# A change to a kernel

A Trainium2 kernel in raw Bass. Each change is traced through the code before it is run; then its result is given, and at the end why.

## The inputs

From the reference program:

~~~python
D_MODEL = 1024
BATCH = 1
SEQ = 256
DEPTH = 2
D_POOL = D_MODEL // 2
POOL_WINDOWS = (2, 4, 8, 16)
N_POOL_GROUPS = len(POOL_WINDOWS)
POOL_GROUP = D_POOL // N_POOL_GROUPS
D_ATTN = D_MODEL // 2
HEAD_DIM = 64
N_HEADS = D_ATTN // HEAD_DIM
DILATED_PATTERNS = ((128, 1), (512, 4), (2048, 16))
Q_BLOCK = 128
D_IN = D_POOL + 3 * D_ATTN
D_FF = 2816
N_EXPERTS = 8
TOP_K = 2
D_FF_EXPERT = 3584
EPS = 1e-6
N_DENSE = (DEPTH + 1) // 2
N_MOE = DEPTH // 2
D_MIX = D_MODEL
N_HEADS_A = 4
N_HEADS_B = 4
N_HEADS_C = D_MIX // HEAD_DIM - N_HEADS_A - N_HEADS_B
ROPE_DIM = HEAD_DIM // 4
ROPE_THETA = 500000.0
MOBA_BLOCK = 256
MOBA_TOPK = 3
DSA_TOPK = 256
IDX_HEADS = 8
IDX_DIM = 64
N_MOD = 9
RMS_EPS = 1e-6
NEG = -1e30
D_IN_2 = sum(SPLIT_SIZES)
_drawn_inputs = setup_inputs
def setup_inputs(seed=0):
    out = dict(first_inputs(seed))
    for name, value in second_inputs(seed + 1).items():
        if name != "x":
            out[name + "_2"] = value
    return out
def setup_inputs(seed=0):
    import zlib
    import numpy as np
    out = dict(_drawn_inputs(seed))
    spreads = {}
    factors = {'b_ada_2': 2.671, 'norm_g_2': 2.771, 'qk_g_2': 8.0, 'out_g_2': 4.263}
    for name, (base, spread) in spreads.items():
        noise = np.random.default_rng([zlib.crc32(name.encode()), seed]).standard_normal(out[name].shape)
        drawn = base * np.exp(spread * noise) if base else spread * noise
        out[name] = __import__('jax').numpy.asarray(drawn.astype(out[name].dtype))
    for name, factor in factors.items():
        out[name] = (out[name] * factor).astype(out[name].dtype)
    return out
~~~

## The kernel

This version passes the check below. Parts that the changes do not touch are left out, as marked.

~~~python
from contextlib import ExitStack
import concourse.bass as bass
import numpy as np
from concourse import mybir
P = 128
T = 256
D = 1024
KB = D // P
TT = T // P
D_FF = 2816
D_FFX = 3584
NE = 8
# ... lines 13 to 30 left out
IN_TILES = ([("f", i) for i in range(IN1_F)] + [("v", i) for i in range(len(IN1_V))],
            [("f", i) for i in range(5)] + [("v", 0), ("f", 5), ("f", 6), ("v", 1), ("v", 2)])
IN_COLS = IN1_V, IN2_V
INDEX_JOBS = {18: (0, 1), 19: (2, 3), 20: (4, 5), 21: (6, 7), 22: (8, 9, 10, 11), 23: (12, 13, 14, 15)}
ROPE_JOBS = {11: (0, 1), 14: (2,), 16: (3,), 17: (4,), 18: (5,), 19: (6,)}
SPREAD_JOBS = {12: (0, 1), 15: (2, 3)}
OUTP = -(-KB // FB)
FF = D_FF // P
FX = D_FFX // P
ADA_PER = 2 * MODB // 4
ADA_SLOTS = 4
ADA_FFN = (0, 2, 3, 4)
MOD_BATCH = {5: 1, 6: 2, 7: 2, 8: 3, 9: 4, 10: 4}
STREAM = [IN1, OUTP, FF, IN1, OUTP, NE * FX] + [FF, IN2, OUTP, FF] * 2
STARTS = [sum(STREAM[:i]) for i in range(len(STREAM) + 1)]
N_TILES = STARTS[-1]
IN_STAGE = (0, 3, 7, 11)
FFN_STAGE = (2, 5, 6, 9, 10, 13)
MOE_STAGE = 5
HEADS = {0: 0, 1: 2, 2: 3, 5: 6, 6: 7, 7: 9, 8: 10, 9: 11, 10: 13}
HEAD_AT = {n: i for i, n in enumerate(HEADS)}
SECOND_AT = {n: i for i, n in enumerate(n for n in HEADS if HEADS[n] in FFN_STAGE)}
# ... lines 53 to 58 stand in the diff
SPLIT_INPUTS = ["n0", "c0", "n1", "n2", "c1", "n5", "n6", "c2", "n7", "n8", "n9", "c3", "n10"]
Y_STAGE = (1, 2, 4, 5, 6, 8, 9, 10, 12, 13)
CONST = {}
_at = 0
for _n, _w in (("ident", P), ("headsel", KB * 16), ("spread", KB * P), ("rot", P), ("after", P),
               ("cmask0", P), ("cmask1", T),
               ("lmult0", P), ("lmult1", T), ("strict", T + P), ("cos", T), ("sin", T),
               ("invcnt", 4 * 16), ("iota", NE), ("slots", CAP)):
    CONST[_n] = (_at, _w)
    _at += _w
N_CONST = _at
VEC = {}
_at = 0
for _n, _w in (("norm_mix", 2 * KB), ("norm_ffn", 2 * KB), ("final", KB), ("cat_g", 2 * KB),
               ("norm_g", 6 * KB), ("out_g", 2 * KB), ("qk_g", 8), ("b_ada", 2 * MODB), ("eps", 1)):
    VEC[_n] = (_at, _w)
    _at += _w
N_VEC = _at
EPS_AT = VEC["eps"][0]
def build(nc, x_in, wstream, astream, crow, wpool, wrouter, vectors, consts, out):
    fp32 = mybir.dt.float32
    fp32r = mybir.dt.float32r
# ... lines 81 to 84 left out
    with ctx:
# ... lines 86 to 99 left out
        branch = sb("branch", [P, 3 * 4 * (16 + T)])
        upad, *win = (branch[:, i * 4 * (16 + T):(i + 1) * 4 * (16 + T)]
                      .rearrange("p (g t) -> p g t", g=4) for i in range(3))
        vtok = sb("vtok", [P, TT, 1032])
        sm = sb("sm", [P, 4, T])
        st_l = [sq[:, 4 * i:4 * i + 3, :].rearrange("p k t -> p (k t)")[:, j * (T + P):(j + 1) * (T + P)]
                for i in range(2) for j in range(2)]
        sm2 = (sm, sq[:, 4:8, :])
        pT = sb("pT", [P, 4, TT, P])
        small = sb("small", [P, 64])
        rope_t = branch[:, 0:4 * T].rearrange("p (i b t) -> p i b t", i=2, b=2)
        cat_sq = branch[:, 0:KB * T].rearrange("p (k t) -> p k t", k=KB)
        relu_l = branch[:, 4 * T:12 * T].rearrange("p (b t) -> p b t", b=8)
        select = (sb("select0", [P, P]), sq[:, 3, :])
        top8 = sb("top8", [P, 8])
        st_d = branch[:, 0:2 * 4 * (T + P)].rearrange("p (b i t) -> p b i t", b=2, i=4)
        norm_s = pT[:, 0:2, :, :].rearrange("p a k t -> p a (k t)")
        sg, hid = sm[:, 0:2, :], sm[:, 2:4, :]
        hid_hi = sb("hid_hi", [P, 2, T], fp32r)
        hid_lo = sb("hid_lo", [P, 2, T], fp32r)
        ytok = proj[:, 0:2 * NE, :].rearrange("p (t j k) c -> p t j (k c)", t=TT, j=2)
        diag, gate = proj[:, 2 * NE, :], proj[:, 2 * NE + 1, :]
        place, gplace = (sq[:, i, :].rearrange("p (t c) -> p t c", t=TT) for i in range(2))
# ... lines 123 to 129 stand in the diff
        htok = vtok[:, :, 0:D]
        up_hi, up_lo = w_hi[:, :, 0:2 * D], w_lo[:, :, 0:2 * D]
        he_hi, he_lo = (w[:, :, 2 * D:3 * D].rearrange("p b (k c) -> p b k c", k=KB) for w in (w_hi, w_lo))
        ye = pT[:, :, :, :].rearrange("p a t c -> p (a t c)")
        wd_hi, wd_lo = (a.rearrange("p (b d) t -> p b (d t)", b=2) for a in (a_hi, a_lo))
        rt = sb("rt", [P, 12, TT, NE])
        wide = ctx.enter_context(nc.sbuf_tensor("wide", [P, 1], mybir.dt.int32))
        slot_of = ctx.enter_context(nc.sbuf_tensor("slot_of", [P, 2, TT], mybir.dt.int32))
        slot_rows = nc.dram_tensor("slot_rows", (NE * CAP, D), fp32).ap()
        slot_out = nc.dram_tensor("slot_out", (NE * CAP, D), fp32).ap()
        mod = sb("mod", [P, 2, MODB])
        mod_all = mod[:, :, :].rearrange("p l b -> p (l b)")
        gs = sb("gs", [P, 6, KB])
        qkg = sb("qkg", [P, 8])
        both = sb("both", [P, 3 * KB + 1])
        hg = sb("hg", [P, 6, KB])
        ones = sb("ones", [P, P])
        cst = sb("cst", [P, N_CONST])
        vec = sb("vec", [P, N_VEC])
        wp = proj[:, 16:20, :].rearrange("p (g h) (i f) -> p (g h i) f", g=4, i=2)
        wr = sb("wr", [P, KB, NE])
        def C(name):
# ... lines 152 to 156 left out
        ps = ctx.enter_context(nc.psum_tensor("ps", [P, 8, 512], fp32))
# ... lines 158 to 173 left out
        const_set = sem("const_set")
# ... lines 175 to 188 left out
        norm_root = sem("norm_root")
# ... lines 190 to 224 left out
        zero_rows = sem("zero_rows")
# ... lines 226 to 234 left out
        ht_ready = sem("ht_ready")
        ht_copied = sem("ht_copied")
# ... lines 237 to 318 left out
        UNITS = []
# ... lines 320 to 327 left out
        def unit_tile(m, u):
            i, _, _, last = UNITS[m // 2][u]
# ... lines 330 to 346 left out
        def head_part(n, half):
            if HEADS[n] in FFN_STAGE:
                return slice(half * D, (half + 1) * D)
            cut = UP if n else TILE // 2
            return slice(half * cut, cut + half * (TILE - cut))
        def norm_at(n):
            return n - (n > 4)
# ... lines 354 to 369 left out
        def _(sp):
# ... lines 371 to 394 left out
        def _(pool):
            nc.gpsimd.memset(ones[:, :], 1.0).then_inc(const_set, 1)
            nc.gpsimd.memset(win[0][:, :, 0:16], 0.0).then_inc(const_set, 1)
            nc.gpsimd.memset(win[1][:, :, 0:16], 0.0).then_inc(const_set, 1)
            nc.gpsimd.memset(upad[:, :, 0:16], 0.0).then_inc(const_set, 1)
            pool.wait_ge(const_set, 4)
            def row():
                pool.dma_start(silu_row, crow).then_inc(crow_in, 16)
            def norm(n):
                for i in range(3):
                    pool.wait_ge(sq_ready, KB * norm_at(n) + 2 * i + 2)
# ... lines 406 to 456 left out
            def zero_slots():
                nc.gpsimd.memset(zeros, 0.0).then_inc(zero_set, 1)
                pool.wait_ge(zero_set, 1)
                for e in range(1, NE):
                    pool.dma_start(slot_rows[e * CAP:(e + 1) * CAP, :], zeros[0:CAP, :]).then_inc(zero_rows, 16)
                pool.dma_start(slot_out[(NE - 1) * CAP:NE * CAP, :], zeros[0:CAP, :]).then_inc(zero_rows, 16)
            def zero_outputs():
                pool.wait_ge(zero_rows, 16 * NE)
                pool.dma_start(slot_out[0:(NE - 1) * CAP, :], slot_rows[CAP:NE * CAP, :]).then_inc(zero_outs, 16)
            def token_rows():
                pool.wait_ge(slots_ready, 2)
                pool.wait_ge(ht_copied, 4)
                pool.wait_ge(zero_outs, 16)
                for j in range(2):
                    for tt in range(TT):
                        nc.gpsimd.indirect_dma_start(
                            slot_rows[:, :], bass.IndirectOffsetOnAxis(ap=slot_of[:, j, tt:tt + 1], axis=0),
                            htok[:, tt, :], None).then_inc(rows_out, 16)
                pool.wait_ge(rows_out, 16 * 4)
                pool.wait_ge(ye_out, ALL_IN * (NE - 1))
                for tt in range(TT):
                    for j in range(2):
                        nc.gpsimd.indirect_dma_start(
                            ytok[:, tt, j, :], None, slot_out[:, :],
# ... lines 481 to 492 stand in the diff
            windows(1)
            norm(3)
            token_rows()
            norm(5)
            pool.wait_ge(x_ready, KB * 4)
            row()
            ada_first(1)
            ada_rest(1)
            norm(6)
            ropes(2)
            sticks(2)
            pool.wait_ge(as_ready, KB * (SPLIT_INPUTS.index("c2") + 1))
            row()
            ada_first(2)
            norm(7)
            ada_rest(2)
            ada_first(3)
            norm(8)
            ada_rest(3)
            norm(9)
            ropes(3)
            sticks(3)
# ... lines 515 to 520 stand in the diff
                stage, at = HEADS[n], head_part(n, half)
                q = SPLITS[stage]
                act.wait_ge(tile_in[STARTS[stage] % NS], 16 * (STARTS[stage] // NS + 1))
                if q >= 2 and unused:
                    act.wait_ge(split_used, q - 1)
                nc.scalar.activation(w_hi[:, q % 2, at], ring[:, STARTS[stage] % NS, at], ACT.Copy)\
                    .then_inc(head_hi, 1)
            def inverse_root(dst, log, squares, eps, scale=1.0):
                after(act, "act", nc.scalar.activation(log, squares, ACT.Ln, scale=scale, bias=eps))
# ... lines 530 to 536 stand in the diff
                    head(n, 1)
                if n == 5:
                    act.wait_ge(both_roots, 1)
                for k in range(KB):
                    if n:
                        act.wait_ge(x_ready, KB * (n - 1 - (n == 5)) + k + 1)
                    nc.scalar.activation(sq[:, k, :], xT[:, k, :], ACT.Square,
                                         scale=both[:, KB + k:KB + k + 1] if n == 5 else D ** -0.5)\
                        .then_inc(sq_ready, 1)
                if early and HEADS[n] not in FFN_STAGE:
# ... lines 547 to 552 stand in the diff
                if n == 3:
                    act.wait_ge(both_squares, 1)
                    after(act, "act", nc.scalar.activation(both[:, KB:2 * KB], both[:, 0:KB], ACT.Ln))
                    nc.scalar.activation(both[:, KB:2 * KB], both[:, KB:2 * KB], ACT.Exp, scale=0.5)\
# ... lines 557 to 563 stand in the diff
                    split_input(f"n{n}", hT, h_ready, KB * n)
                elif n >= 5:
                    for k in range(KB):
                        act.wait_ge(normed, KB * (n - 5) + k + 1)
                        if k == 0:
                            act.wait_ge(mod_done, MOD_BATCH[n])
                        shift = mod[:, (n - 5) // 3, 3 * ((n - 5) % 3) * KB + k:
                                    3 * ((n - 5) % 3) * KB + k + 1]
                        nc.scalar.activation(a_hi[:, k, :], sq[:, k, :], ACT.Identity, bias=shift)\
                            .then_inc(ah_ready, 1)
                        if n == 5:
                            nc.scalar.activation(hT[:, k, :], xT[:, k, :], ACT.Square).then_inc(final_sq, 1)
                if n in HEADS:
                    stage = HEADS[n]
                    if stage in FFN_STAGE:
                        second(n, 1).then_inc(hi_ready, 1)
                    else:
                        hi_tile(stage, 1)
            def second(n, half):
                stage, at = HEADS[n], slice(half * D, (half + 1) * D)
                r, q = (STARTS[stage] + 1) % NS, (SPLITS[stage] + 1) % 2
                act.wait_ge(split_used, SPLITS[stage])
# ... lines 586 to 691 left out
                else:
                    inverse_root(sq[0:16, 0, :], sq[0:16, 0, :], SS[0:16, 0:T], vec[0:16, EPS_AT:EPS_AT + 1])\
                        .then_inc(root_ready, 1)
            def second_root(m):
                act.wait_ge(css_ready, 2 * m + 2)
                if m < 2:
                    inverse_root(proj[:, 15, :], proj[:, 15, :], ps[:, 7, 0:T], V("eps"), 1.0 / 512)\
                        .then_inc(cat_root, 1)
                else:
                    inverse_root(sq[0:16, 1, :], sq[0:16, 1, :], SS[0:16, T:2 * T], vec[0:16, EPS_AT:EPS_AT + 1])\
                        .then_inc(root_ready, 1)
            def cat_hi(m, part):
                for p in part:
                    k = CAT_ORDER[m // 2][p]
                    act.wait_ge(cat_ready, KB * m + p + 1)
                    nc.scalar.activation(a_hi[:, k, :], cat[:, k, :], ACT.Copy).then_inc(ah_ready, 1)
            def cat_norm(m):
                cat_hi(m, range(4, CAT_FIRST[m // 2]))
                second_root(m)
                cat_hi(m, range(CAT_FIRST[m // 2], KB))
                if m < 2:
# ... lines 713 to 718 stand in the diff
                        in_copies(m, first=14)
                        for j in range(2):
                            act.wait_ge(z_ready, 2 * m + j + 1)
                            nc.scalar.activation(cat[:, 2 * j:2 * j + 2, :],
                                                 ps[:, 6 + j, :].rearrange("p (b t) -> p b t", b=2),
                                                 ACT.Copy).then_inc(z_copied, 1)
                    if i == 1:
                        act.wait_ge(z_copied, 2 * (m + 1))
                        nc.scalar.activation(sq[:, 0:4, :], cat[:, 0:4, :], ACT.Square).then_inc(csq_ready, 1)
                    if i in (1, 2, 3):
                        hi_half(IN_STAGE[m] + 1, (i - 1) // 2, (i - 1) % 2)
                    if i == 4:
                        cat_hi(m, range(4))
                softmax_units(m, 4, between)
                cat_norm(m)
            def mixer2(m):
                in_copies(m)
                for h in range(10):
                    n = 8 * (m - 2) + h
                    if h < 8:
                        act.wait_ge(zt_ready, n + 1)
# ... lines 740 to 771 left out
            def ffn(f, n):
                base, stage = chunks_before(f), FFN_STAGE[f]
                q0, i0 = SPLITS[stage], STARTS[stage]
                def chunk(c, r=0, last=False):
# ... lines 776 to 782 left out
                    if last and f in NORM_AFTER:
                        act.wait_ge(gu_ready, base + c)
                        for half in range(2 if HEADS[NORM_AFTER[f]] in FFN_STAGE else 1):
                            head(NORM_AFTER[f], half, unused=False)
# ... lines 787 to 794 left out
                    nc.scalar.activation(sm[:, c % 2::2, :], gu[:, :, T:2 * T], ACT.Copy).then_inc(gu_copied, 1)
                    if f == 2 and c == 0:
                        act.wait_ge(final_ss, 1)
                        inverse_root(norm_s[:, 0, :], norm_s[:, 0, :], ps[:, FINAL_BANK, 0:T], V("eps"), 1.0 / D)\
# ... lines 799 to 810 left out
            def up_hi_half(n, r, half):
                s, n_in = moe_tile(n)
                act.wait_ge(tile_in[s], r * (16 * FX // NS) + n_in)
                nc.scalar.activation(up_hi[:, n % 2, half * D:(half + 1) * D], ring[:, s, half * D:(half + 1) * D],
# ... lines 815 to 824 left out
            def moe_wide():
                for _ in range(PIECES * (NE - 1)):
# ... lines 827 to 927 left out
        def _(dve):
            dve.wait_ge(x_loaded, 16 * 2)
            dve.wait_ge(const_set, 4)
            def head(n, half):
                at = head_part(n, half)
                r, q = STARTS[HEADS[n]] % NS, SPLITS[HEADS[n]] % 2
                dve.wait_ge(head_hi, 2 * HEAD_AT[n] + half + 1)
                nc.vector.tensor_tensor(w_lo[:, q, at], ring[:, r, at], w_hi[:, q, at], ALU.subtract)\
                    .then_inc(head_lo, 1)
            def norm(n):
                if n >= 5:
                    s_at = lambda k: 3 * ((n - 5) % 3) * KB + k
                    e = SPLIT_INPUTS.index(f"n{n}")
                elif n < 3:
                    e = SPLIT_INPUTS.index(f"n{n}")
                if n == 5:
                    head(n, 0)
                    head(n, 1)
                if n in (2, 6, 9):
                    head(n, 1)
                if n in SECOND_AT:
                    stage = HEADS[n]
                    dve.wait_ge(second_hi, SECOND_AT[n] + 1)
# ... lines 951 to 959 stand in the diff
                        nc.vector.scalar_tensor_tensor(hT[:, k, :], xT[:, k, :], g, norm_s[:, 1, :],
                                                       ALU.mult, ALU.mult).then_inc(h_ready, 1)
                    else:
                        by = both[:, 2 * KB + k:2 * KB + k + 1] if n == 5 else gs[:, n - 5, k:k + 1]
                        nc.vector.scalar_tensor_tensor(sq[:, k, :], xT[:, k, :], by, norm_s[:, 1, :],
                                                       ALU.mult, ALU.mult).then_inc(normed, 1)
                def rest(k):
                    dve.wait_ge(ah_ready, KB * e + k + 1)
                    if n >= 5:
                        dve.wait_ge(normed, KB * (n - 5) + k + 1)
                        at = s_at(k)
                        nc.vector.scalar_tensor_tensor(
                            a_lo[:, k, :], sq[:, k, :], mod[:, (n - 5) // 3, at:at + 1], a_hi[:, k, :],
                            ALU.add, ALU.subtract).then_inc(as_ready, 1)
                    else:
                        dve.wait_ge(h_ready, KB * n + k + 1)
                        nc.vector.tensor_tensor(a_lo[:, k, :], hT[:, k, :], a_hi[:, k, :],
                                                ALU.subtract).then_inc(as_ready, 1)
                if n == 3:
                    for k in range(KB):
                        scaled(k)
                else:
                    scaled(0)
                    for k in range(1, KB):
                        scaled(k)
                        rest(k - 1)
                        if n == 0 and k == 4:
                            head(0, 1)
                    rest(KB - 1)
                if n in HEADS:
                    stage = HEADS[n]
                    dve.wait_ge(head_lo, 2 * HEAD_AT[n] + 2)
                    if stage in FFN_STAGE:
                        dve.sem_inc(split_ready, 1)
                        lo(stage, 1, D, UP, 2 * SPLITS[stage] + 1, False)
# ... lines 995 to 1010 left out
            def residual(r, gate=None, early=None):
                for k in range(KB):
                    if early and k == 6:
                        head(early, 0)
                        head(early, 1)
# ... lines 1016 to 1069 left out
                                            ALU.subtract).then_inc(as_ready, 1)
                if m < 2:
                    dve.wait_ge(cat_root, 2 * m + 1)
                for p in range(first):
                    scaled(p)
                if m < 2:
                    lo_outproj(m, 1, 0)
                for p in range(first):
                    rest(p)
                if m < 2:
                    dve.wait_ge(cat_root, 2 * m + 2)
                scaled(first)
                for p in range(first + 1, KB):
                    scaled(p)
                    rest(p - 1)
                rest(KB - 1)
                if m < 2:
                    lo_outproj(m, 1, 1)
                lo_tiles(IN_STAGE[m] + 1, range(2, OUTP))
            def lo_outproj(m, j, h):
                stage = IN_STAGE[m] + 1
                lo(stage, j, h * TILE // 2, (h + 1) * TILE // 2, 2 * (SPLITS[stage] + j) + h, h == 1)
# ... lines 1092 to 1098 stand in the diff
            def mixer2(m):
                l = m - 2
                tiles = STREAM[IN_STAGE[m]]
                def qk_scaled(blocks):
                    for b in blocks:
                        dve.wait_ge(spread_ready, KB * l + b // 2 + 1)
                        nc.vector.scalar_tensor_tensor(proj[:, b, :], proj[:, b, :],
                                                       qkg[:, 4 * l + b // 2:4 * l + b // 2 + 1],
                                                       ps[:, 4 + b // 2 % 2, (b % 2) * T:(b % 2 + 1) * T],
                                                       ALU.mult, ALU.mult).then_inc(qk_ready, 1)
                def roped(i):
                    b, w = PAIRS[i]
                    n = len(PAIRS) * l + i
                    dve.wait_ge(rot_ready, n + 1)
                    if n >= 2:
                        dve.wait_ge(rope_ready, n - 1)
                    term = rope_t[:, i % 2, 0:w, :]
                    after(dve, "dve", nc.vector.tensor_tensor(
                        term, ps[:, 7 - i % 2, 0:w * T].rearrange("p (b t) -> p b t", t=T),
                        C("sin").unsqueeze(1).broadcast_to([P, w, T]), ALU.mult))
                    dve.wait_ge(cos_ready, n + 1)
                    nc.vector.tensor_tensor(proj[:, b:b + w, :], proj[:, b:b + w, :], term, ALU.add)\
# ... lines 1121 to 1133 left out
                def take_eight(i):
                    dve.wait_ge(ir_used, 16 * l + 8 * (i // 8) + 8)
                    sc = select[i // 8][:, 0:P * (i // 8 + 1)]
                    after(dve, "dve", nc.vector.max(top8[:, :], sc))
                    after(dve, "dve", nc.vector.match_replace(sc, top8[:, :], sc, TAKEN))
# ... lines 1139 to 1158 left out
                take_eight(0)
# ... lines 1160 to 1162 left out
                for i in range(1, 6):
                    take_eight(i)
                for h in range(2):
                    lo_outproj(m, 0, h)
                for i in range(6, 9):
                    take_eight(i)
                def softplus(h):
                    n = 8 * l + h
                    dve.wait_ge(l_ready, n + 1)
                    if n >= 2:
                        dve.wait_ge(spm_ready, n - 1)
                        dve.wait_ge(a_exp, n - 1)
                    z = ps[:, stick_bank(n), 0:T + P]
                    after(dve, "dve", nc.vector.scalar_tensor_tensor(
                        st_d[:, n % 2, 0, :], z, 0.0, st_l[n % 4], ALU.max, ALU.add))
                    nc.vector.tensor_tensor(st_d[:, n % 2, 1, :], st_d[:, n % 2, 0, :], z,
                                            ALU.subtract).then_inc(sp_ready, 1)
                def exponent(h):
                    g = 8 * l + h
                    dve.wait_ge(af_ready, g + 1)
                    dve.wait_ge(sp_ready, g + 1)
                    nc.vector.tensor_tensor(st_d[:, g % 2, 1, :], st_d[:, g % 2, 1, :],
                                            ps[:, 2 + g % 2, 0:T + P], ALU.add).then_inc(arg_ready, 1)
# ... lines 1186 to 1195 stand in the diff
                        return
                    for tt in range(TT):
                        sc = select[tt][:, 0:P * (tt + 1)]
                        after(dve, "dve", nc.vector.tensor_scalar(sc, sc, 2 * NEG * 1e7, -NEG,
                                                                  ALU.is_le, ALU.mult))
                        after(dve, "dve", nc.vector.scalar_tensor_tensor(sc, sc, NEG, C(f"cmask{tt}"),
                                                                         ALU.add, ALU.add))
                softmax_units(m, [C("cmask0"), C("cmask1"), select[0][:, :], select[1]], meanwhile)
                cat_norm(m)
            def ffn(f, n):
                base, stage = chunks_before(f), FFN_STAGE[f]
                q0, i0 = SPLITS[stage], STARTS[stage]
                def ada_block(i, n_in, at):
                    dve.wait_ge(ada_in[i % ADA_SLOTS], n_in + 16 * (i // ADA_SLOTS + 1))
                    w = ada_w[:, i % ADA_SLOTS, :]
                    nc.vector.scalar_tensor_tensor(w, w, 1.0, silu_row, ALU.mult, ALU.mult,
                                                   accum_out=at).then_inc(ada_used, 1)
                def chunk(c, r=0, last=False, blocks=()):
                    b = c % 2
                    if c and not last:
                        n_part = 2 * q0 + up_part(c + 1)
# ... lines 1217 to 1221 left out
                    if last and f in NORM_AFTER:
                        for half in range(2 if HEADS[NORM_AFTER[f]] in FFN_STAGE else 1):
                            head(NORM_AFTER[f], half)
# ... lines 1225 to 1236 left out
                    nc.vector.tensor_tensor(sm[:, b::2, :], sm[:, b::2, :], gu[:, :, 0:T], ALU.add)\
# ... lines 1238 to 1265 left out
            def both_norms():
                g = V("final", 0, KB)
                after(dve, "dve", nc.vector.tensor_tensor(both[:, 0:KB], g, g, ALU.mult))
                nc.vector.tensor_scalar(both[:, 0:KB], both[:, 0:KB], EPS, 1.0 / D, ALU.add, ALU.mult)\
# ... lines 1270 to 1279 left out
            def up_lo_half(n, r, half):
                s, _ = moe_tile(n)
                dve.wait_ge(xup_hi, r * (2 * FX) + (2 * n + half + 1))
                at = slice(half * D, (half + 1) * D)
                nc.vector.tensor_tensor(up_lo[:, n % 2, at], ring[:, s, at], up_hi[:, n % 2, at],
                                        ALU.subtract).then_inc(xup_lo, 1)
            def down_lo(n, r, signal):
                s, _ = moe_tile(n)
# ... lines 1288 to 1492 left out
            ffn(0, FF)
            residual(1)
            norm(2)
            both_norms()
            mixer1(1)
            residual(2)
            norm(3)
            router()
            moe()
            for l in range(2):
                norm(5 + 3 * l)
                ffn(2 + 2 * l, FF)
                if l == 0:
                    dve.wait_ge(x_ready, KB * 5)
                residual(4 + 3 * l, 3 * l)
                norm(6 + 3 * l)
                mixer2(2 + l)
                residual(5 + 3 * l, 3 * l + 1, early=7 + 3 * l)
                norm(7 + 3 * l)
                ffn(3 + 2 * l, FF)
                residual(6 + 3 * l, 3 * l + 2)
# ... lines 1514 to 1521 stand in the diff
                return mm(o, stationary[1], moving[0], start=False, stop=stop, skip_group_check=True)
            def parts(stage, i, a, b):
                q = (SPLITS[stage] + i) % 2
                return w_hi[:, q, a:b], w_lo[:, q, a:b]
            def wait_half(stage, i, k):
                if k % (KB // 2) == 0:
                    pe.wait_ge(split_ready, 2 * (SPLITS[stage] + i) + k // (KB // 2) + 1)
            def wait_input(name, k):
                pe.wait_ge(as_ready, KB * SPLIT_INPUTS.index(name) + k + 1)
            def norm(n):
                for i, k in enumerate((0, 2, 6, 4, 7)):
                    if k < 6:
                        pe.wait_ge(pair_ready, 3 * norm_at(n) + k // 2 + 1)
                    else:
                        pe.wait_ge(sq_ready, KB * norm_at(n) + k + 1)
# ... lines 1537 to 1543 stand in the diff
                    pe.wait_ge(final_sq, k + 1)
                    ins = mm(ps[:, FINAL_BANK, 0:T], ones[:, :], hT[:, k, :], start=k == 0, stop=k == KB - 1)
                ins.then_inc(final_ss, 1)
            def wait_head(n, k):
                half = head_half(n, k)
                if half is not None:
                    pe.wait_ge(head_lo, 2 * HEAD_AT[n] + half + 1)
                wait_input(f"n{n}", k)
            def wait_h(n, k):
                pe.wait_ge(h_ready, KB * n + k + 1)
            def inproj(m, n):
                u = UNITS_BEFORE[m]
                stage = IN_STAGE[m]
                for b in range(FB):
                    if u + b >= 4:
                        pe.wait_ge(in_copied, u + b - 3)
                for k in range(KB):
                    wait_head(n, k)
                    for b in range(FB):
                        at = k * COLS + b * P
                        ins = mm3(ps[:, (u + b) % 4, 0:T], parts(stage, 0, at, at + P),
                                  (a_hi[:, k, :], a_lo[:, k, :]), k == 0, k == KB - 1)
# ... lines 1566 to 1589 left out
            def early_scores(m, n):
# ... lines 1591 to 1596 left out
                if n == 14:
                    pe.wait_ge(d_ready, m + 1)
                    for g in range(4):
                        ins = mm(ps[:, 6 + g // 2, (g % 2) * T:(g % 2 + 1) * T], wp[:, 4 * m + g, :],
# ... lines 1601 to 1603 left out
            def between_units(m, n):
# ... lines 1605 to 1608 left out
                for j in ROPE_JOBS.get(n, ()):
# ... lines 1610 to 1619 left out
                    mm(ps[:, 7 - j % 2, 0:w * T], C("rot"), proj[:, b:b + w, :], start=True, stop=True)\
                        .then_inc(rot_ready, 1)
                for p in SPREAD_JOBS.get(n, ()):
# ... lines 1623 to 1625 left out
                    for b in (2 * p, 2 * p + 1):
                        ins = mm(ps[:, 4 + p % 2, (b % 2) * T:(b % 2 + 1) * T], C("spread")[0:16, b * P:(b + 1) * P],
                                 norm_s[0:16, 1, :], start=True, stop=True)
                    ins.then_inc(spread_ready, 1)
                for i in INDEX_JOBS.get(n, ()):
# ... lines 1631 to 1643 left out
                    mm(ps[:, index_bank(i), 0:P * (tt + 1)], proj[r:r + HD, 8 + j // 2, tt * P:(tt + 1) * P],
                       proj[r:r + HD, 12, 0:P * (tt + 1)], start=True, stop=True).then_inc(il_ready, 1)
            def outproj(m):
# ... lines 1647 to 1650 left out
                for p, k in enumerate(CAT_ORDER[m // 2]):
                    if m >= 2 and p == CAT_FIRST[1]:
                        cat_spread(m, 1)
                    if m < 2 and p == 0:
                        fill(3, 3)
                    if m >= 2 and p == CAT_FIRST[1]:
                        fill(3, 2)
# ... lines 1658 to 1677 left out
            def fill(bank, n):
                for _ in range(n):
                    mm(ps[:, bank, 0:T], ones[:, :], C("cos"), start=True, stop=True)
            def scores(u, tt, qb, kb):
# ... lines 1682 to 1684 left out
                for h in range(4):
                    r = (h % 2) * HD
                    ins = mm(ps[:, h % 2, (h // 2) * T:(h // 2) * T + nk],
# ... lines 1688 to 1698 left out
            def values(u, tt, v0):
# ... lines 1700 to 1702 left out
                for h in range(4):
                    r = (h % 2) * HD
                    for kt in range(tt + 1):
                        ins = mm(ps[r:r + HD, 4 + u % 2, (h // 2) * P:(h // 2 + 1) * P],
# ... lines 1707 to 1709 left out
            def attend(m, q0, k0):
                step = 4 if m >= 2 else 2
                for u in range(-1 if m >= 2 else 0, 4):
                    if u < 2:
                        v = u + 2
                        scores(4 * m + v, v % 2, q0 + step * (v // 2), k0 + step * (v // 2))
                        if m >= 2 and u < 1:
                            if u < 0:
                                pe.wait_ge(co_copied, 4 * (m - 2) + 3)
                            fill(4, 2)
                    if u >= 0:
# ... lines 1721 to 1723 left out
                        if u == 2 and m < 2:
                            pe.wait_ge(o_copied, 4 * m + 1)
                            fill(4, 1)
# ... lines 1727 to 1729 left out
                        if u == 0:
                            if m < 2:
                                pe.wait_ge(in_copied, UNITS_BEFORE[m + 1])
                            fill(4, 1)
                        if u >= 2:
                            pe.wait_ge(o_copied, 4 * m + u - 1)
                            fill(4 + u % 2, 1 if m < 2 and u == 2 else 2)
# ... lines 1737 to 1755 left out
            def column_sums(o, squares, start=True, stop=True):
                for b in range(2):
                    ins = mm(o, ones[:, :], squares[:, b, :], start=start and b == 0, stop=stop and b == 1)
                return ins
            def cat_spread(m, g):
                l = m - 2
                pe.wait_ge(root_ready, 3 * l + g + 2)
                for p in ((0, 1, 2, 3, 4, 5), (6, 7))[g]:
                    k = CAT_ORDER[1][p]
                    ins = mm(ps[:, (0, 1, 7, 6)[p // 2], (k % 2) * T:(k % 2 + 1) * T],
# ... lines 1766 to 1772 left out
            def head_sums(ready, squares, blocks, first=True, last=True, at=0):
                for i, b in enumerate(blocks):
                    ins = mm(SS[0:16, at:at + T], C("headsel")[:, b * 16:(b + 1) * 16], squares[:, b, :],
# ... lines 1776 to 1779 left out
            def mixer2(m, n):
# ... lines 1781 to 1785 left out
                def logits(h):
# ... lines 1787 to 1791 left out
                    mm(z[:, 0:T], proj[r:r + HD, 17 + b, 0:P], proj[r:r + HD, 13 + b, :],
                       start=True, stop=True)
                    mm(z[:, T:T + P], proj[r:r + HD, 17 + b, P:T], proj[r:r + HD, 13 + b, P:T],
                       start=True, stop=True).then_inc(zt_ready, 1)
                def weigh(h):
# ... lines 1797 to 1804 left out
                    mm(o[:, 0:T], vtok[:, 0, v0:v0 + HD], st_d[:, nn % 2, 3, 0:T], start=True, stop=False)
                    mm(o[:, P:T], vtok[:, 1, v0:v0 + HD], st_d[:, nn % 2, 3, T:T + P], start=False,
# ... lines 1807 to 1809 left out
                for h in range(10):
# ... lines 1811 to 1816 left out
                    if h < 8:
                        if h >= 2:
                            pe.wait_ge(arg_ready, nn - 1)
                        fill(2 + nn % 2, 5 if h == 0 else 1)
# ... lines 1821 to 1823 left out
                        mm(a[:, 0:T], C("after"), spm[:, 0:T], start=True, stop=False)
                        mm(a[:, P:T], ones[:, :], spm[:, T:T + P], start=False, stop=True)
                        mm(a[:, T:T + P], C("after"), spm[:, T:T + P], start=True, stop=True)\
# ... lines 1827 to 1831 left out
            def ffn(f, n, norm_n):
                base, stage = chunks_before(f), FFN_STAGE[f]
                q0 = SPLITS[stage]
                def up(c, r=0):
# ... lines 1836 to 1839 left out
                    for k, g in [(k, g) for k in range(KB) for g in range(2)] if c < 2 else \
# ... lines 1841 to 1850 left out
                        mm(ps[:, bank, :], hi, a_parts[:, :, k, :], start=k == 0, stop=k == KB - 1,
                           skip_group_check=True)
                        ins = mm(ps[:, bank, 0:T], lo, a_hi[:, k, :], start=False, stop=k == KB - 1,
# ... lines 1854 to 1875 left out
                for c in range(lead, n - 1):
                    up(c)
                    down(c - 1)
                up(n - 1)
                down(n - 2)
                down(n - 1)
            def router():
                for k in range(KB):
                    wait_h(3, k)
                    ins = mm(ps[0:NE, 6, 0:T], wr[:, k, :], hT[:, k, :], start=k == 0, stop=k == KB - 1)
                ins.then_inc(logit_rows, 1)
                for i in range(4):
                    if i == 2:
                        pe.wait_ge(logit_copied, 1)
                        for tt in range(TT):
                            ins = nc.tensor.transpose(ps[:, 6, T + tt * NE:T + (tt + 1) * NE],
                                                      logit_row[:, tt * P:(tt + 1) * P], C("ident")[0:NE, 0:NE])
                        ins.then_inc(logit_ready, 1)
                    if i >= 2:
                        pe.wait_ge(ht_copied, i - 1)
                    for j in range(4):
                        ins = nc.tensor.transpose(ps[:, 4 + i % 2, j * P:(j + 1) * P],
# ... lines 1898 to 1903 stand in the diff
                mm(ps[:, 7, 0:NE], before, m0, start=True, stop=True)
                mm(ps[:, 7, NE:2 * NE], before, m1, start=True, stop=False)
# ... lines 1906 to 1911 stand in the diff
                def up(j, c, n_in):
                    s, b = (t0 + j) % NS, j % 2
                    pe.wait_ge(tile_in[s], n_in)
                    w = ring[:, s, 0:UP].rearrange("p (k g f) -> p k g f", k=KB, g=2)
                    pe.wait_ge(hid_wide, c + 1)
                    for g in range(2):
                        for k in range(KB):
                            ins = mm(ps[:, 4 + b, g * T:(g + 1) * T], w[:, k, g, :], hT[:, k, :],
                                     start=k == 0, stop=k == KB - 1)
                    ins.then_inc(gu_wide, 1)
                def down(j, c, first=False):
                    s, b = (t0 + j) % NS, j % 2
                    pe.wait_ge(hid_wide, c + 3)
                    w = ring[:, s, UP:].rearrange("p (d f) -> p d f", d=KB)
                    for d in range(KB):
                        ins = mm(Y[:, d, :], w[:, d, :], hid[:, b, :], start=first and d % 2 == 0,
                                 stop=False, skip_group_check=True)
                    ins.then_inc(tile_used, 1)
                with nc.tensor.Fori(0, NE) as e:
                    pe.wait_ge(diag_wide, e + 1)
                    for tt in range(TT):
                        ins = mm(ps[:, 6, tt * P:(tt + 1) * P], ones[:, :], diag[:, tt * P:(tt + 1) * P],
# ... lines 1934 to 1948 left out
            def gather(half, bank):
                for k in range(4 * half, 4 * half + 4):
                    for tt in range(TT):
                        ins = mm(ps[:, bank, (k % 4) * CAP:(k % 4 + 1) * CAP], htok[:, tt, k * P:(k + 1) * P],
                                 place[:, tt, 0:CAP], start=tt == 0, stop=tt == TT - 1)
                ins.then_inc(xg_ready, 1)
            def moe_fast():
# ... lines 1956 to 1973 left out
                def down(n, r):
# ... lines 1975 to 1977 left out
                    for i, (h, w) in enumerate(((hid_hi, wd_hi), (hid_hi, wd_lo), (hid_lo, wd_hi))):
                        for half in range(2):
                            ins = mm(ps[0:CAP, bank + half, :], h[:, b, 0:CAP], w[:, b, half * D // 2:(half + 1) * D // 2],
# ... lines 1981 to 1994 left out
                def scatter_half(half, bank):
                    for d in range(4 * half, 4 * half + 4):
                        ins = mm(ps[:, bank + d % 4 // 2, (d % 2) * T:(d % 2 + 1) * T], ye[0:CAP, d * P:(d + 1) * P],
# ... lines 1998 to 2073 left out
def _ffn_tiles(wg, wu, wd):
    n = wg.shape[1] // P
    gu = np.stack([w.reshape(KB, P, n, P).transpose(2, 1, 0, 3) for w in (wg, wu)], axis=3)
    return np.concatenate([gu.reshape(n, P, 2 * D), wd.reshape(n, P, D)], axis=2)
def _col(v):
    return np.asarray(v).reshape(-1, P).T
def _constants():
    c = np.zeros((P, N_CONST), np.float32)
# ... lines 2082 to 2087 left out
    sel = np.zeros((P, KB, 16))
# ... lines 2089 to 2091 left out
    spread = np.zeros((P, KB, P))
    spread[0:16] = sel.transpose(2, 1, 0)
    put("spread", spread)
    rot = np.zeros((P, P))
# ... lines 2096 to 2113 left out
    cos, sin = np.ones((P, T), np.float32), np.zeros((P, T), np.float32)
# ... lines 2115 to 2124 left out
def kernel(**inputs):
# ... lines 2126 to 2154 left out
    astream = np.concatenate([a["w_ada_2"][l].T.reshape(MODB, P, D) for l in range(2)])
# ... lines 2156 to 2160 left out
    host = {
# ... lines 2162 to 2164 left out
        "crow": np.broadcast_to(a["c_2"].reshape(1, D), (P, D)),
# ... lines 2166 to 2178 left out
    return y.transpose(1, 0, 2).reshape(1, D, T).transpose(0, 2, 1)
~~~

## The check

Each version is built for the chip and then run in the instruction-level simulator with its race detector on. The run must end, and the outputs must be finite and agree with the reference within bounds. A version can fail by a data race, a semaphore race, a deadlock, NaN or inf, wrong values, a read of memory that it has not written, or a refusal by the build. The simulator fills memory that was never written with NaN and refuses most reads of bytes that still belong to an earlier tile.

## Change 1, to the kernel above

~~~diff
--- before.py
+++ after.py
@@ -53,6 +53,7 @@
 CAT_ORDER = (0, 1, 2, 3, 4, 5, 6, 7), (4, 5, 6, 7, 0, 1, 2, 3)
 CAT_FIRST = 4, 6
 FINAL_AT = 8
+WARM = 28
 FINAL_BANK = 3
 NORM_AFTER = {0: 2, 2: 6, 3: 8, 4: 9}
 SPLITS = [STARTS[i] - (STREAM[MOE_STAGE] if i > MOE_STAGE else 0) for i in range(len(STREAM) + 1)]
@@ -123,7 +124,7 @@
         scatter = sq[:, 2, :]
         logit_row = sq[0:NE, 3, :]
         rows = sq[:, 4:8, :].rearrange("p k t -> p (k t)")
-        zeros = sm[:, :, :].rearrange("p k t -> p (k t)")
+        zeros = branch[:, 0:D]
         ada_w = proj[:, 0:ADA_SLOTS * D // T, :].rearrange("p k t -> p (k t)").rearrange(
             "p (s n) -> p s n", s=ADA_SLOTS)
         silu_row = vtok[:, 0, 0:D]
@@ -481,12 +482,12 @@
                             bass.IndirectOffsetOnAxis(ap=slot_of[:, j, tt:tt + 1], axis=0)).then_inc(rows_back, 16)
                 pool.wait_ge(rows_back, 16 * 4)
             norm(0)
-            zero_slots()
             windows(0)
             pool.wait_ge(as_ready, KB * (SPLIT_INPUTS.index("c0") + 1))
             row()
             ada_first(0)
             norm(1)
+            zero_slots()
             zero_outputs()
             ada_rest(0)
             norm(2)
@@ -515,6 +516,7 @@
             norm(10)
         @block.scalar
         def _(act):
+            nc.scalar.preload_act_table_set("natural_log_exp_and_others")
             act.wait_ge(x_loaded, 16 * 2)
             act.wait_ge(const_set, 4)
             def head(n, half, unused=True):
@@ -530,7 +532,7 @@
                 return nc.scalar.activation(dst, log, ACT.Exp, scale=-0.5)
             def norm(n):
                 early = n in NORM_AFTER.values()
-                if n in (0, 2, 5, 6, 8, 9):
+                if n in (2, 5, 6, 8, 9):
                     nc.scalar.preload_act_table_set("natural_log_exp_and_others")
                 if n in HEADS and n and not early:
                     head(n, 0)
@@ -547,6 +549,8 @@
                     head(n, 1)
                 if n in SECOND_AT:
                     second(n, 0).then_inc(second_hi, 1)
+                if n == 0:
+                    head(n, 0)
                 act.wait_ge(ss_ready, norm_at(n) + 1)
                 inverse_root(norm_s[:, 1, :], norm_s[:, 0, :], SS[:, 0:T],
                              both[:, 3 * KB:3 * KB + 1] if n == 5 else V("eps")).then_inc(norm_root, 1)
@@ -557,7 +561,6 @@
                         .then_inc(both_roots, 1)
                 if n in HEADS:
                     if n == 0:
-                        head(n, 0)
                         head(n, 1)
                     act.sem_inc(hi_ready, 1 if HEADS[n] in FFN_STAGE else 2)
                 if n < 3:
@@ -713,6 +716,8 @@
                     hi_half(IN_STAGE[m] + 1, 1, 1)
                 hi_outproj(IN_STAGE[m] + 1)
             def mixer1(m):
+                if m:
+                    act.wait_ge(zero_rows, 16 * NE)
                 in_copies(m, end=14)
                 def between(i):
                     if i == 0:
@@ -951,9 +956,9 @@
                     q = (SPLITS[stage] + 1) % 2
                     nc.vector.tensor_tensor(w_lo[:, q, 0:D], ring[:, (STARTS[stage] + 1) % NS, 0:D],
                                             w_hi[:, q, 0:D], ALU.subtract).then_inc(second_lo, 1)
-                dve.wait_ge(norm_root, norm_at(n) + 1)
                 if n == 0:
                     head(0, 0)
+                dve.wait_ge(norm_root, norm_at(n) + 1)
                 def scaled(k):
                     if n < 4:
                         g = V("norm_ffn" if n % 2 else "norm_mix", (n // 2) * KB + k)
@@ -1092,7 +1097,6 @@
             def mixer1(m):
                 lo_tiles(IN_STAGE[m], range(2, STREAM[IN_STAGE[m]]))
                 dve.wait_ge(consts_loaded, 16 * 3)
-                dve.wait_ge(zero_rows, 16 * NE)
                 softmax_units(m, [C(f"lmult{i % 2}") for i in range(4)],
                               lambda i: lo_outproj(m, 0, i - 1) if i else None)
                 cat_norm(m)
@@ -1186,10 +1190,10 @@
                 for h in range(9):
                     if h < 8:
                         softplus(h)
-                        if h < 7:
-                            take_eight(9 + h)
                     if h > 0:
                         exponent(h - 1)
+                    if h < 7:
+                        take_eight(9 + h)
                 def meanwhile(i):
                     if i:
                         lo_outproj(m, 1, i - 1)
@@ -1514,8 +1518,10 @@
         @block.tensor
         def _(pe):
             mm = nc.tensor.matmul
+            pe.wait_ge(const_set, 4)
+            for _ in range(WARM):
+                mm(ps[:, 7, 0:P], ones[:, :], ones[:, :], start=True, stop=True)
             pe.wait_ge(x_loaded, 16 * 2)
-            pe.wait_ge(const_set, 4)
             def mm3(o, stationary, moving, start, stop):
                 mm(o, stationary[0], moving[0], start=start, stop=False, skip_group_check=True)
                 mm(o, stationary[0], moving[1], start=False, stop=False, skip_group_check=True)
@@ -1537,7 +1543,7 @@
                     ins = mm(SS[:, 0:T], ones[:, :], sq[:, k, :], start=i == 0, stop=i == 4)
                 ins.then_inc(ss_ready, 1)
                 if n in HEADS:
-                    for _ in range(8):
+                    for _ in range(6):
                         mm(ps[:, 7, 0:T], ones[:, :], xT[:, 0, :] if n == 0 else C("cos"), start=True, stop=True)
             def final_sum():
                 for k in range(KB):
@@ -1898,6 +1904,7 @@
                                                   hT[:, 4 * (i % 2) + j, (i // 2) * P:(i // 2 + 1) * P],
                                                   C("ident"))
                     ins.then_inc(ht_ready, 1)
+                fill(5, 7)
                 pe.wait_ge(mask_ready, 1)
                 m0, m1 = rt[:, 0, 0, :], rt[:, 0, 1, :]
                 before = C("strict")[:, 0:P]
@@ -1906,6 +1913,7 @@
                 mm(ps[:, 7, NE:2 * NE], ones[:, :], m0, start=False, stop=True)
                 mm(ps[:, 7, 2 * NE:3 * NE], ones[:, :], m0, start=True, stop=False)
                 mm(ps[:, 7, 2 * NE:3 * NE], ones[:, :], m1, start=False, stop=True).then_inc(pos_ready, 1)
+                fill(5, 2)
                 pe.wait_ge(ht_copied, 4)
             def moe_wide():
                 t0 = STARTS[MOE_STAGE]
~~~

### Trace

1. The hunks in order:
 - `WARM = 28` is a new constant.
 - `zeros` moves from `sm` to `branch[:, 0:D]`.
 - On Pool, `zero_slots()` moves from before `windows(0)` to after `norm(1)`. It touches `zero_set`, `zero_rows`, `slot_rows` and `slot_out`.
 - On ACT, the table preload moves from `norm(0)` to the top of the block.
 - On ACT, `head(0, 0)` moves ahead of the `ss_ready` wait. It touches `w_hi` and `head_hi`.
 - ACT `mixer1(1)` gains a `zero_rows` wait.
 - On DVE, `head(0, 0)` moves ahead of the `norm_root` wait.
 - DVE `mixer1` loses its `zero_rows` wait.
 - In DVE `mixer2`, `take_eight(9 + h)` follows `exponent(h - 1)`.
 - On PE, 28 warm matmuls go to bank 7 after the `const_set` wait.
 - The fill in PE `norm` drops from 8 matmuls to 6.
 - The PE `router` gains `fill(5, 7)` after the transpose loop and `fill(5, 2)` after the position matmuls.

2. `zeros` size and aliasing. `branch` has 3*4*272 = 3264 columns, and `zeros` takes 0..1023. `upad` is columns 0..1087, so `zeros` lies inside `upad`. The zero pads of `upad` are at columns 0-15, 272-287, 544-559 and 816-831. Does the memset spoil them? It writes 0.0, the value already there. `win[0]` starts at column 1088 and is untouched.

3. Is `upad` still in use when Pool sets `zeros`? Pool runs `windows(0)`, then `norm(1)`, whose first wait is `sq_ready` at 8*1 + 2 = 10. ACT's squares for n = 1 wait `x_ready`, which follows the residual of mixer 0, hence its output projection. So mixer 0 is past its window branch by then.
 Next writer: ACT's input copies of mixer 1. ACT now has `act.wait_ge(zero_rows, 16 * NE)` = 128 before `in_copies(1, end=14)`. Seven DMAs for e = 1..7 plus one to `slot_out` make 8*16 = 128, so all reads of `zeros` have landed. The body of `in_copies` is left out, but the wait precedes the call.

4. Does the removed DVE wait leave something open? It guarded `sm` while `zeros` lived there, and `sm` is no longer read by those DMAs. `token_rows` still waits `zero_outs` 16, and `zero_outputs` still waits `zero_rows` 128. Can ACT's new wait hang? Pool reaches `zero_slots()` after `norm(1)`, which needs nothing from ACT's mixer 1. That closes it.

5. Preload and `head(0, 0)`. The set loaded at the top is the one `norm(0)` used to load, and it holds the Ln and Exp of `inverse_root`. ACT `head(0, 0)` has q = SPLITS[0] = 0, so it skips `split_used` and waits only for the first tile. It makes `head_hi` 1, and `head(0, 1)` then makes it 2. DVE `head(0, 0)` waits `head_hi` >= 2*0+0+1 = 1, which ACT now gives before waiting `ss_ready`. No cycle arises, and `scaled(0)` still follows the `norm_root` wait.

6. `take_eight` order. For h = 0..6 it runs i = 9..15, as before, and h = 7 and 8 run none. Its wait is `ir_used` >= 16l + 16, already demanded by `take_eight(8)` earlier. `exponent(h - 1)` waits `af_ready` and `sp_ready` of unit h-1, whose softplus ran one trip earlier. For PE the h-1 unit needs `arg_ready` of h-3 at most, also done. Coming sooner, `exponent` cannot create a wait on `take_eight`. `top8` is used only inside `take_eight`, and `after` encloses its printed accesses.

7. Warm matmuls. `pe.wait_ge(const_set, 4)` covers the memset of `ones`, since all four increments are needed. Each of the 28 writes `ps[:, 7, 0:P]` with start and stop set, 128 columns in one bank. They stand at the head of PE's stream, so no result has yet been produced in bank 7 for any reader. The next bank 7 writes printed on PE are the norm fills, and the Trainium skill's TensorE page says matmuls start and complete in program order. Dropping two fills removes only writes that nothing reads.

8. Router fills. `fill(bank, n)` issues `mm(ps[:, bank, 0:T], ones[:, :], C("cos"), start=True, stop=True)`, so `fill(5, 7)` overwrites columns 0..255 of bank 5 seven times. Who else uses bank 5 there? The loop above writes `ps[:, 4 + i % 2, j * P:(j + 1) * P]` for j = 0..3, filling 512 columns:
 - i = 0: bank 4, no wait on `ht_copied`.
 - i = 1: bank 5, no wait on it.
 - i = 2: bank 4, after `pe.wait_ge(ht_copied, 1)`.
 - i = 3: bank 5, after `pe.wait_ge(ht_copied, 2)`.
 After i = 3, `ht_ready` becomes 4, and bank 5 holds the fourth block of transposed `hT`, which a copy must move to `htok`.

9. Is that fourth copy finished before `fill(5, 7)`? The fill stands at loop-sibling indentation, directly after the increment of `ht_ready`. The strongest `ht_copied` wait PE has passed is 2, which covers blocks 0 and 1. The next wait is `pe.wait_ge(mask_ready, 1)`, and it comes after the fill. `pe.wait_ge(ht_copied, 4)` is later still, after `fill(5, 2)`. Could the copier be ahead anyway? It cannot start block 3 before the transposes complete, and PE issues the fills at once behind them. The engine of the copy is in left-out lines, but it must be another one, since PE cannot read PSUM. The Trainium skill's PSUM page says that a TensorE write together with a ScalarE or VectorE access of one bank and quadrant collides, with no arbitration by the chip.

10. Could another path order it? That would need a PE wait between the last transpose and the fill that follows the fourth copy. No line stands between `ins.then_inc(ht_ready, 1)` and `fill(5, 7)` in the diff. The suspicion holds: columns 0..255 of bank 5, holding blocks j = 0 and 1 of i = 3, are written by PE while the copy out of them is unordered with it. `fill(5, 2)` has only `mask_ready` before it, and the printed lines tie that to no fourth copy.

11. Weighing. The `zeros` move, the ACT and DVE reorderings and the warm-up close by printed waits. The `fill(5, 7)` overwrite does not. It is unordered on every schedule, in the path that every run takes through `router()`. Overwritten rows would also give wrong values (`htok` would hold sums of cosines), but the detector meets the unordered pair first. The forecast is a data race in PSUM bank 5 between the router's filler matmuls and the copy of the last transposed block.

Verdict before the run: it fails with a data race (chance of passing: 3 in 100).

### Result

The version failed with a data race.

~~~text
PsumBankConflict: PSUM bank conflict (core 0): Activation READ(ps) and the earlier PE WRITE(ps) both use PSUM bank 5, partitions 0-31, and nothing orders them: the earlier instruction is PE instruction #2651 and engine Activation is only synchronized with PE instructions through #2644.
Prior Instruction I-15531 :  PE Matmult out=[dt.float32@ps_set+2560:[[4096, 128], [1, 256]]] in=[dt.float32@cst_set+2688:[[3384, 128], [1, 256]], dt.float32@ones_set:[[128, 128], [1, 128]]] start_tensor_calc=True stop_tensor_calc=True tile_size=(128, 128) tile_position=(0, 0) 
Current Instruction I-1302 : ACT Activation wait:S[ht_ready]>=4 out=[dt.float32@vtok_set+1544:[[2064, 128], [1, 512]]] in=[dt.float32@ps_set+2560:[[4096, 128], [1, 512]], 0, 1, 0] func=ActivationFunctionType.Copy  update:S[ht_copied]++1
~~~

## Trying a fix

Step 9 found it: PE #2651 is the seventh `fill(5, 7)` matmul after #2644, the last transpose, at offset 2560 = 5*512. ACT I-1302, waiting `ht_ready` >= 4, reads there. `fill(5, 2)` repeats the slip. Both need a bank with no pending reader; bank 3 keeps them unblocked.

~~~diff
--- before.py
+++ after.py
@@ -1905,5 +1905,5 @@
                                                   C("ident"))
                     ins.then_inc(ht_ready, 1)
-                fill(5, 7)
+                fill(3, 7)
                 pe.wait_ge(mask_ready, 1)
                 m0, m1 = rt[:, 0, 0, :], rt[:, 0, 1, :]
@@ -1914,5 +1914,5 @@
                 mm(ps[:, 7, 2 * NE:3 * NE], ones[:, :], m0, start=True, stop=False)
                 mm(ps[:, 7, 2 * NE:3 * NE], ones[:, :], m1, start=False, stop=True).then_inc(pos_ready, 1)
-                fill(5, 2)
+                fill(3, 2)
                 pe.wait_ge(ht_copied, 4)
             def moe_wide():
~~~

Before the router, PE waits `h_ready` of norm 3, which follows the residual of mixer 1 and ACT's `norm_root`, so earlier readers of bank 3 should be finished. Later users likely start with a fresh PE write in queue order. No count or space changes. The risks are a left-out access to bank 3 during routing and a later fault in the reordered `mixer2`, which the stopped run may not have reached. Chance of passing: 88 in 100.

The patched version passed the check.

The run confirms that bank 3 is free of the conflict at both fillers; it was not run on a chip. The patch cures the fault: PE no longer writes the bank being read, no wait is added, and all nine filler matmuls stay. The `fill(5, 2)` line was not tested alone. That earlier readers of bank 3 were finished and that later users start with a fresh write rested partly on left-out lines, and the forecast marked them only with "should be" and "likely".

## Why change 1 failed

The deciding rule is the message's: two engines used one PSUM bank with nothing ordering them. A count that PE raises orders the reader behind the producer, but not PE's next write behind the reader.

Before the change no printed PE instruction between the transposes and `pe.wait_ge(ht_copied, 4)` wrote bank 5; the position matmuls use bank 7.

The Trainium skill's PSUM page says the chip does not arbitrate, raises `PSUM_COLLISION` and mostly returns wrong data to the reader. By that page the copy could read wrong data on the chip; this was not run there.

The trace in hindsight. Steps 8 and 9 decided it, and they hold. The figures of steps 2 and 3, `12 * 272 = 3264` and `8 * 16 = 128`, hold too.

Step 9 left the copying engine open, since its lines are left out, and argued only that it is not PE; the message names Activation. Step 3 took the next writer of `branch` from the left-out body of `in_copies`. The patched version keeps the `zeros` move, the reorderings and the warm-up, so the check finds nothing in them. Step 10's doubt about `fill(5, 2)` as a second fault is not settled by any run: the message does not report it, and the patched version names bank 3 in that call.

To carry over. When filler matmuls are added to keep TensorE busy, check that the chosen PSUM bank's last reader is ordered before the filler, by a wait or a chain of waits; a semaphore that PE increments orders the reader after the producer, not the filler after the reader.
